# Rescheduling the w_down block-difference sums earlier, with a separate pool for the up-projection scratch tile

A Trainium2 kernel in Tile, reviewed for correctness before it was run.

## The reference

~~~python
import jax, jax.numpy as jnp
from jax import lax
import numpy as np
D_MODEL = 1024
BATCH = 1
SEQ = 512
DEPTH = 1
N_ATTN_HEADS = 8
HEAD_DIM = 64
ATTN_WIDTH = N_ATTN_HEADS * HEAD_DIM
CONV_GROUPS = 8
CONV_WIDTH = 512
CONV_K = 3
D_FF = 4 * D_MODEL
PLE_DIM = 256
Q_BLOCK = 128
EPS = 1e-6
SPLIT_SIZES = (ATTN_WIDTH, ATTN_WIDTH, ATTN_WIDTH, CONV_WIDTH, CONV_WIDTH, CONV_WIDTH, D_MODEL, D_MODEL)
SPLIT_POINTS = tuple(int(v) for v in np.cumsum(SPLIT_SIZES)[:-1])
D_IN = sum(SPLIT_SIZES)
kernel_name = 'hybrid_stickbreak_shortconv_block'
def rms_norm(x, g):
    xf = x.astype(jnp.float32)
    var = jnp.mean(xf * xf, axis=-1, keepdims=True)
    return (xf * lax.rsqrt(var + EPS) * g.astype(jnp.float32)).astype(x.dtype)
def stick_breaking_attention(q, k, v):
    b, h, s, dh = q.shape
    nblk = s // Q_BLOCK
    scale = dh ** -0.5
    kf = k.astype(jnp.float32)
    vf = v.astype(jnp.float32)
    q_blocks = q.reshape(b, h, nblk, Q_BLOCK, dh).transpose(2, 0, 1, 3, 4)
    key_pos = jnp.arange(s, dtype=jnp.int32)
    starts = jnp.arange(nblk, dtype=jnp.int32) * Q_BLOCK
    def block(args):
        qb, start = args
        z = jnp.einsum('bhqd,bhkd->bhqk', qb.astype(jnp.float32), kf) * scale
        q_pos = start + jnp.arange(Q_BLOCK, dtype=jnp.int32)
        causal = key_pos[None, :] < q_pos[:, None]
        log_beta = jax.nn.log_sigmoid(z)
        log_keep = jnp.where(causal, log_beta - z, 0.0)
        between = lax.cumsum(log_keep, axis=3, reverse=True) - log_keep
        w = jnp.where(causal, jnp.exp(log_beta + between), 0.0)
        return jnp.einsum('bhqk,bhkd->bhqd', w, vf)
    out = lax.map(block, (q_blocks, starts))
    return out.transpose(1, 2, 0, 3, 4).reshape(b, h, s, dh).astype(q.dtype)
def causal_depthwise_conv(u, w):
    c = u.shape[-1]
    return lax.conv_general_dilated(
        u, w[:, None, :].astype(u.dtype), window_strides=(1,),
        padding=((CONV_K - 1, 0),), dimension_numbers=('NWC', 'WIO', 'NWC'),
        feature_group_count=c)
def setup_inputs(seed: int = 0) -> dict:
    key = jax.random.key(seed)
    ks = jax.random.split(key, 20)
    f32 = jnp.float32
    def nrm(k, shape, fan_in):
        return jax.random.normal(k, shape, f32) * (fan_in ** -0.5)
    def gain(k, shape):
        return jnp.ones(shape, f32) + 0.05 * jax.random.normal(k, shape, f32)
    return {
        'x': jax.random.normal(ks[0], (BATCH, SEQ, D_MODEL), f32),
        'p': jax.random.normal(ks[1], (DEPTH, BATCH, SEQ, PLE_DIM), f32),
        'g_pre_mix': gain(ks[2], (DEPTH, D_MODEL)),
        'w_in': nrm(ks[3], (DEPTH, D_MODEL, D_IN), D_MODEL),
        'b_gate': 0.1 * jax.random.normal(ks[4], (DEPTH, 2 * D_MODEL), f32),
        'w_conv': nrm(ks[5], (DEPTH, CONV_K, CONV_WIDTH), CONV_K),
        'w_attn_out': nrm(ks[6], (DEPTH, ATTN_WIDTH, D_MODEL), ATTN_WIDTH),
        'w_conv_out': nrm(ks[7], (DEPTH, CONV_WIDTH, D_MODEL), CONV_WIDTH),
        'w_o': nrm(ks[8], (DEPTH, D_MODEL, D_MODEL), D_MODEL),
        'g_post_mix': gain(ks[9], (DEPTH, D_MODEL)),
        'g_pre_mlp': gain(ks[10], (DEPTH, D_MODEL)),
        'w_up': nrm(ks[11], (DEPTH, D_MODEL, D_FF), D_MODEL),
        'w_down': nrm(ks[12], (DEPTH, D_FF, D_MODEL), D_FF),
        'g_post_mlp': gain(ks[13], (DEPTH, D_MODEL)),
        'g_ple': gain(ks[14], (DEPTH, D_MODEL)),
        'w_ple_gate': nrm(ks[15], (DEPTH, D_MODEL, D_MODEL), D_MODEL),
        'w_ple_proj': nrm(ks[16], (DEPTH, PLE_DIM, D_MODEL), PLE_DIM),
    }
def reference(x, p, g_pre_mix, w_in, b_gate, w_conv, w_attn_out, w_conv_out, w_o,
              g_post_mix, g_pre_mlp, w_up, w_down, g_post_mlp, g_ple, w_ple_gate, w_ple_proj):
    bsz, seq, _ = x.shape
    for i in range(DEPTH):
        h = rms_norm(x, g_pre_mix[i])
        proj = h @ w_in[i]
        q, k, v, cb, cc, cu, ga, gc = jnp.split(proj, SPLIT_POINTS, axis=-1)
        def heads(t):
            return t.reshape(bsz, seq, N_ATTN_HEADS, HEAD_DIM).transpose(0, 2, 1, 3)
        o = stick_breaking_attention(heads(q), heads(k), heads(v))
        o = o.transpose(0, 2, 1, 3).reshape(bsz, seq, ATTN_WIDTH)
        y_attn = o @ w_attn_out[i]
        y_conv = (cb * causal_depthwise_conv(cc * cu, w_conv[i])) @ w_conv_out[i]
        gates = jax.nn.sigmoid(jnp.concatenate([ga, gc], axis=-1) + b_gate[i])
        gate_attn, gate_conv = jnp.split(gates, 2, axis=-1)
        mixed = (gate_attn * y_attn + gate_conv * y_conv) @ w_o[i]
        x = x + rms_norm(mixed, g_post_mix[i])
        h = rms_norm(x, g_pre_mlp[i])
        f = jnp.square(jax.nn.relu(h @ w_up[i])) @ w_down[i]
        x = x + rms_norm(f, g_post_mlp[i])
        ple_gate = jax.nn.sigmoid(rms_norm(x, g_ple[i]) @ w_ple_gate[i])
        x = x + ple_gate * (p[i] @ w_ple_proj[i])
    return x
_drawn_inputs = setup_inputs
def setup_inputs(seed=0):
    import zlib
    import numpy as np
    out = dict(_drawn_inputs(seed))
    spreads = {}
    factors = {'g_ple': 23.681}
    for name, (base, spread) in spreads.items():
        noise = np.random.default_rng([zlib.crc32(name.encode()), seed]).standard_normal(out[name].shape)
        drawn = base * np.exp(spread * noise) if base else spread * noise
        out[name] = __import__('jax').numpy.asarray(drawn.astype(out[name].dtype))
    for name, factor in factors.items():
        out[name] = (out[name] * factor).astype(out[name].dtype)
    return out
~~~

## The kernel before

This version passed the check below.

~~~python
from contextlib import ExitStack
import concourse.bass as bass
import concourse.tile as tile
from concourse import mybir
from concourse.masks import make_identity
from concourse._compat import with_exitstack
F32 = mybir.dt.float32
F32R = mybir.dt.float32r
BF16 = mybir.dt.bfloat16
AF = mybir.ActivationFunctionType
ALU = mybir.AluOpType
PE = mybir.EngineType.PE
SP = mybir.EngineType.SP
P = 128
S = 512
D = 1024
NT = S // P
NK = D // P
H = 8
DH = 64
FF = 4096
NJ = FF // P // 2
LATE = 150
EPS = 1e-6
CUTS = [[slice(0, 512), slice(512, 1024)]] * 3 + [[slice(0, 512), slice(512, 768), slice(768, 1024)]]
BLK = {3: (0, 512), 2: (512, 384), 0: (896, 128), 1: (1024, 256)}
WBLK = {0: (0, 512), 1: (512, 384), 3: (896, 128), 2: (1024, 256)}
@with_exitstack
def hybrid_block(ctx, tc, x, p, g_pre_mix, w_in, b_gate, w_conv, w_attn_out, w_conv_out, w_o,
                 g_post_mix, g_pre_mlp, w_up, w_down, g_post_mlp, g_ple, w_ple_gate, w_ple_proj, out):
    nc = tc.nc
    ctx.enter_context(tc.manual_schedule(engines={PE, SP}))
    x = x[0]
    out = out[0]
    p = p[0]
    w_in, w_conv, w_attn_out, w_conv_out = w_in[0], w_conv[0], w_attn_out[0], w_conv_out[0]
    w_o, w_up, w_down, w_pg, w_pp = w_o[0], w_up[0], w_down[0], w_ple_gate[0], w_ple_proj[0]
    big = ctx.enter_context(tc.tile_pool(name="big", bufs=16))
    wts = ctx.enter_context(tc.tile_pool(name="wts", bufs=13))
    raws = ctx.enter_context(tc.tile_pool(name="raws", bufs=4))
    tmp = ctx.enter_context(tc.tile_pool(name="tmp", bufs=7))
    gbp = ctx.enter_context(tc.tile_pool(name="gbp", bufs=2))
    one = ctx.enter_context(tc.tile_pool(name="one", bufs=1))
    sml = ctx.enter_context(tc.tile_pool(name="sml", bufs=8))
    psp = ctx.enter_context(tc.tile_pool(name="psp", bufs=8, space=bass.MemoryType.PSUM))
    sums = ctx.enter_context(tc.tile_pool(name="sums", bufs=1, space=bass.MemoryType.DRAM))
    def bigt(shape, dt=F32R, name="big"):
        return big.tile(shape, dt, tag="big", name=name)
    def bank():
        return psp.tile([P, 512], F32, tag="ps", name="ps")
    def tm(dt=F32):
        return tmp.tile([P, 512], dt, tag="tmp", name="tmp")
    def split(hi, lo, src):
        nc.scalar.copy(hi, src)
        nc.vector.tensor_tensor(lo, src, hi.bitcast(F32), op=ALU.subtract)
    def weights(loads, shape):
        raw = raws.tile(shape, F32, tag="raw", name="raw")
        for sel, src in loads(raw):
            nc.sync.dma_start(sel, src)
        lo = wts.tile(shape, F32R, tag="w", name="wlo")
        hi = wts.tile(shape, F32R, tag="w", name="whi")
        half = shape[1] // 2
        for sl in (slice(0, half), slice(half, 2 * half)):
            split(hi[:, sl], lo[:, sl], raw[:, sl])
        return hi, lo
    def w4(dt=F32):
        return wts.tile([P, 2, 512], dt, tag="w", name="w4")
    def wcols(w, c0):
        src = w[:, c0:c0 + P].rearrange("(k p) m -> p k m", p=P)
        return weights(lambda t: [(t, src)], [P, NK, P])
    def wrow(w, k):
        return weights(lambda t: [(t, w[k * P:(k + 1) * P, :])], [P, D])
    def mm3(ps, lh, ll, rh, rl, start, stop, onto=False):
        nc.tensor.matmul(ps, lh, rh, start=start, stop=False, skip_group_check=onto)
        nc.tensor.matmul(ps, lh, rl, start=False, stop=False, skip_group_check=onto)
        nc.tensor.matmul(ps, ll, rh, start=False, stop=stop, skip_group_check=onto)
    def proj(w, xs, nk=NK, k0=0):
        ps = bank()
        for k in range(nk):
            xh, xl = xs(k)
            mm3(ps, w[0][:, k0 + k], w[1][:, k0 + k], xh, xl, k == 0, k == nk - 1)
        return ps
    ident = one.tile([P, P], F32, name="ident")
    make_identity(nc, ident)
    mhalf = one.tile([P, 1], F32, name="mhalf")
    nc.gpsimd.memset(mhalf, -0.5)
    junk = one.tile([P, D], BF16, name="junk")
    cols = one.tile([P, 28], F32, name="cols")
    gcol = one.tile([P, NK], F32, name="gcol")
    def gain(g):
        t = gbp.tile([P, D], F32, tag="gb", name="gb")
        nc.sync.dma_start(t, g.broadcast_to([P, D]))
        return t
    def rstd_of(parts):
        ss = []
        for a in parts:
            s = sml.tile([P, 1], F32, tag="ss", name="ss")
            nc.scalar.activation(junk[:, 0:a.shape[-1]], a, AF.Square, scale=1.0 / 32.0, accum_out=s)
            ss.append(s)
        m = sml.tile([P, 1], F32, tag="ms", name="ms")
        if len(ss) == 1:
            nc.vector.tensor_scalar(m, ss[0], EPS, None, op0=ALU.add)
        else:
            nc.vector.scalar_tensor_tensor(m, ss[0], EPS, ss[1], op0=ALU.add, op1=ALU.add)
        r = sml.tile([P, 1], F32, tag="rs", name="rs")
        nc.gpsimd.tensor_tensor(r, m, mhalf, op=ALU.pow)
        return r
    def transposed2(dst, hn, t):
        tok = slice(t * P, (t + 1) * P)
        for g in range(2):
            ps = bank()
            for i in range(4):
                nc.tensor.transpose(ps[:, i * P:(i + 1) * P], hn[g][:, i * P:(i + 1) * P], ident)
            split(dst[0][g][:, :, tok], dst[1][g][:, :, tok], ps.rearrange("p (a b) -> p a b", b=P))
    def hpair(name):
        return ([bigt([P, 4, S], name=name + "h") for _ in range(2)],
                [bigt([P, 4, S], name=name + "l") for _ in range(2)])
    def mov(hp):
        return lambda k: (hp[0][k // 4][:, k % 4, :], hp[1][k // 4][:, k % 4, :])
    xin = [bigt([P, 2, D], F32, "xin") for _ in range(2)]
    vr = [bigt([P, 4, 512], F32, "vr") for _ in range(2)]
    vw = ([bigt([P, 4, 512], name="vh") for _ in range(2)], [bigt([P, 4, 512], name="vl") for _ in range(2)])
    def load_x(t):
        nc.sync.dma_start(xin[t // 2][:, t % 2, :], x[t * P:(t + 1) * P, :])
    def load_v(i):
        nc.sync.dma_start(vr[i // 2][:, 2 * (i % 2):2 * (i % 2) + 2, :],
                          w_in[i * 256:(i + 1) * 256, 1024:1536].rearrange("(k p) m -> p k m", p=P))
    def split_v(i):
        split(vw[0][i // 4][:, i % 4], vw[1][i // 4][:, i % 4], vr[i // 4][:, i % 4])
    load_x(0)
    grow = one.tile([8, P], F32, name="grow")
    nc.sync.dma_start(grow, g_pre_mix.rearrange("o (a b) -> (o a) b", b=P))
    load_x(1)
    for i in range(4):
        load_v(i)
    load_x(2)
    load_x(3)
    crow = one.tile([28, P], F32, name="crow")
    nc.sync.dma_start(crow[0:16, :], b_gate.rearrange("o (a b) -> (o a) b", b=P))
    nc.sync.dma_start(crow[16:28, :], w_conv.rearrange("o (a b) -> (o a) b", b=P))
    nc.scalar.activation(cols[:, 0:1], mhalf, AF.Sigmoid)
    warm = bank()
    def warmup(n):
        for _ in range(n):
            nc.tensor.transpose(warm[:, 0:P], ident, ident)
    h1 = hpair("h1")
    v2 = [bigt([P, 2, H, P], name="v2") for _ in range(2)]
    def head_scale(t, r):
        xt = xin[t // 2][:, t % 2, :]
        for hf in range(2):
            cs = slice(hf * 512, (hf + 1) * 512)
            done = nc.vector.tensor_scalar(xt[:, cs], xt[:, cs], r, None, op0=ALU.mult)
        return done
    def head_turn(t):
        xt = xin[t // 2][:, t % 2, :]
        ps = []
        for g in range(2):
            ps.append(bank())
            for i in range(4):
                k = 4 * g + i
                nc.tensor.transpose(ps[g][:, i * P:(i + 1) * P], xt[:, k * P:(k + 1) * P], ident)
        return ps
    def head_split(t, ps, ks):
        tok = slice(t * P, (t + 1) * P)
        for k in ks:
            g, i = k // 4, k % 4
            hi, lo = h1[0][g][:, i, tok], h1[1][g][:, i, tok]
            pk = ps[g][:, i * P:(i + 1) * P]
            nc.scalar.activation(hi, pk, AF.Copy, scale=gcol[:, k:k + 1])
            nc.vector.scalar_tensor_tensor(lo, pk, gcol[:, k:k + 1], hi.bitcast(F32), op0=ALU.mult, op1=ALU.subtract)
    def v_mm(t, ps, k):
        tok = slice(t * P, (t + 1) * P)
        mm3(ps, h1[0][k // 4][:, k % 4, tok], h1[1][k // 4][:, k % 4, tok],
            vw[0][k // 4][:, k % 4, :], vw[1][k // 4][:, k % 4, :], k == 0, k == NK - 1)
    def v_out(t, ps):
        split(v2[t // 2][:, t % 2, :, 0:DH], v2[t // 2][:, t % 2, :, DH:P], ps.rearrange("p (h d) -> p h d", d=DH))
    warmup(14)
    pc = bank()
    nc.tensor.transpose(pc[:, 0:8], grow, ident[0:8, 0:8])
    warmup(8)
    xs = [xin[t // 2][:, t % 2, :] for t in range(NT)]
    rs = {0: rstd_of([xs[0]])}
    nc.scalar.copy(gcol, pc[:, 0:8])
    scaled = head_scale(0, rs[0])
    with tc.issue_after(scaled.ins):
        rs[1] = rstd_of([xs[1]])
    ps0 = head_turn(0)
    head_split(0, ps0, range(0, 4))
    split_v(0)
    head_scale(1, rs[1])
    vps = [bank(), bank()]
    v_mm(0, vps[0], 0)
    ps1 = head_turn(1)
    split_v(1)
    head_split(1, ps1, range(0, 2))
    head_split(0, ps0, range(4, 6))
    head_split(1, ps1, range(2, 4))
    v_mm(0, vps[0], 1)
    for k in range(2):
        v_mm(1, vps[1], k)
    for k in range(2, NK):
        split_v(k)
        if k == 2:
            head_split(1, ps1, range(4, 6))
        if k == 3:
            for t in range(2):
                head_split(t, [ps0, ps1][t], range(6, 8))
        if k == 4:
            rs[2] = rstd_of([xs[2]])
            head_scale(2, rs[2])
        if k == 6:
            ps2 = head_turn(2)
        if k == 7:
            head_split(2, ps2, range(8))
            rs[3] = rstd_of([xs[3]])
            head_scale(3, rs[3])
        for t in range(2):
            v_mm(t, vps[t], k)
    for t in range(2):
        v_out(t, vps[t])
    for t in range(2, NT):
        ps = bank()
        for k in range(NK):
            if t == 2 and k == 4:
                head_split(3, head_turn(3), range(8))
            v_mm(t, ps, k)
        v_out(t, ps)
    pc = bank()
    nc.tensor.transpose(pc[:, 0:28], crow, ident[0:28, 0:28])
    nc.scalar.copy(cols, pc[:, 0:28])
    hx = mov(h1)
    wd = w_down.rearrange("(h j p) n -> j h p n", h=2, p=P)
    wsum = [sums.tile([P, 4, 2, 512], F32, name=f"wsum{i}") for i in range(NJ // 2)]
    unsaved = []
    def save_sums():
        while unsaved:
            dst, src = unsaved.pop(0)
            nc.sync.dma_start(dst, src)
    made = iter(range(NJ))
    def make_sums(eng=None):
        eng = eng or nc.gpsimd
        save_sums()
        j = next(made)
        q = []
        for h in range(2):
            t = w4()
            nc.sync.dma_start(t, wd[j][h].rearrange("p (c n) -> p c n", c=2))
            q += [t[:, 0], t[:, 1]]
        dst = wsum[j // 2][:, :, j % 2, :]
        o = [w4(), w4()]
        t1, t2, t3, t4 = (o[i // 2][:, i % 2] for i in range(4))
        for r, x_, y_ in ((t1, q[1], q[0]), (t2, q[3], t1), (t3, q[3], q[1]), (t4, q[2], t2)):
            eng.tensor_tensor(r, x_, y_, op=ALU.subtract)
        unsaved.extend([(dst[:, 0:2], o[0]), (dst[:, 2:4], o[1])])
    def proj_q(j):
        a, b = st = [bigt([P, 3, S], name="st") for _ in range(2)]
        ps = proj(wcols(w_in, j * P), hx)
        nc.scalar.copy(a[0:64, 0], ps[0:64])
        nc.vector.tensor_tensor(a[64:128, 0], ps[0:64], a[0:64, 0].bitcast(F32), op=ALU.subtract)
        nc.scalar.copy(b[64:128, 0], ps[64:128])
        nc.vector.tensor_tensor(b[0:64, 0], ps[64:128], b[64:128, 0].bitcast(F32), op=ALU.subtract)
        return st
    def proj_k(j, st):
        ps = proj(wcols(w_in, 512 + j * P), hx)
        for s_, r, o in ((st[0], slice(0, 64), slice(64, 128)), (st[1], slice(64, 128), slice(0, 64))):
            for d in (r, o):
                nc.scalar.copy(s_[d, 1], ps[r])
                nc.vector.tensor_tensor(s_[d, 2], ps[r], s_[r, 1].bitcast(F32), op=ALU.subtract)
    def scores(st):
        beta = bigt([P, 1280], F32, "beta")
        keep = bigt([P, 1280], F32, "keep")
        for group in ((3,), (2, 0), (1,)):
            ps = bank()
            base = BLK[group[0]][0]
            for qb in group:
                c0, n = BLK[qb]
                c0 -= base
                lhs = st[:, 0, qb * P:(qb + 1) * P]
                nc.tensor.matmul(ps[:, c0:c0 + n], lhs, st[:, 1, 0:n], start=True, stop=False)
                nc.tensor.matmul(ps[:, c0:c0 + n], lhs, st[:, 2, 0:n], start=False, stop=True)
            n = sum(BLK[qb][1] for qb in group)
            nc.scalar.activation(beta[:, base:base + n], ps[:, 0:n], AF.Sigmoid, scale=0.125)
            nc.scalar.activation(keep[:, base:base + n], ps[:, 0:n], AF.Sigmoid, scale=-0.125)
        for qb in (3, 2, 0, 1):
            c0, n = BLK[qb]
            dg = slice(c0 + n - P, c0 + n)
            for t_, fill in ((beta, 0.0), (keep, 1.0)):
                nc.gpsimd.affine_select(t_[:, dg], t_[:, dg], pattern=[[-1, P]], compare_op=ALU.is_gt,
                                        fill=fill, base=0, channel_multiplier=1)
            kr = keep[:, c0:c0 + n][:, ::-1]
            nc.vector.tensor_tensor_scan(kr, kr, kr, 1.0, op0=ALU.mult, op1=ALU.bypass)
            nc.vector.tensor_tensor(beta[:, c0:c0 + n - 1], beta[:, c0:c0 + n - 1], keep[:, c0 + 1:c0 + n],
                                    op=ALU.mult)
        return beta
    def wtrans(w):
        wh = bigt([P, 1280], name="wth")
        wl = bigt([P, 1280], name="wtl")
        for group in ((0,), (1, 3), (2,)):
            ps = bank()
            base = WBLK[group[0]][0]
            n = 0
            for kb in group:
                c0 = WBLK[kb][0] - base
                for qb in range(kb, NT):
                    o = BLK[qb][0] + kb * P
                    nc.tensor.transpose(ps[:, c0 + (qb - kb) * P:c0 + (qb - kb + 1) * P], w[:, o:o + P], ident)
                n += WBLK[kb][1]
            split(wh[:, base:base + n], wl[:, base:base + n], ps[:, 0:n])
        return wh, wl
    oy_h = [bigt([P, 4, S], name="oyh") for _ in range(2)]
    oy_l = [bigt([P, 4, S], name="oyl") for _ in range(2)]
    def av(h, wt, of):
        ps = bank()
        for kb in range(NT):
            c0, n = WBLK[kb]
            lhs = v2[kb // 2][:, kb % 2, h, :]
            for i in range(2):
                nc.tensor.matmul(ps[:, kb * P:S], lhs, wt[i][:, c0:c0 + n], start=(kb == 0 and i == 0),
                                 stop=(kb == NT - 1 and i == 1))
        r, o = (slice(0, 64), slice(64, 128)) if h % 2 == 0 else (slice(64, 128), slice(0, 64))
        sh = tm()
        nc.scalar.copy(sh[r], ps[o])
        nc.vector.tensor_tensor(of[r], ps[r], sh[r], op=ALU.add)
        if h % 2 == 1:
            split(oy_h[0][:, h // 2], oy_l[0][:, h // 2], of)
    def conv_c(c):
        ps = proj(wcols(w_in, 2048 + c * P), hx)
        ct = tm()
        nc.scalar.copy(ct, ps)
        return ct
    def conv_u(c, ct):
        ps = proj(wcols(w_in, 2560 + c * P), hx)
        nc.vector.tensor_tensor(ct, ct, ps, op=ALU.mult)
        y = tm()
        wc = [cols[:, 16 + i * 4 + c:17 + i * 4 + c] for i in range(3)]
        nc.vector.tensor_scalar(y, ct, wc[2], None, op0=ALU.mult)
        for i, d in ((1, 1), (0, 2)):
            nc.vector.scalar_tensor_tensor(y[:, d:S], ct[:, 0:S - d], wc[i], y[:, d:S], op0=ALU.mult, op1=ALU.add)
        return y
    def conv_b(c, y):
        ps = proj(wcols(w_in, 1536 + c * P), hx)
        nc.vector.tensor_tensor(y, ps, y, op=ALU.mult)
        split(oy_h[1][:, c], oy_l[1][:, c], y)
    def gate(j, which):
        ps = proj(wcols(w_in, 3072 + 1024 * which + j * P), hx)
        sg = tm()
        nc.scalar.activation(sg, ps, AF.Sigmoid, bias=cols[:, 8 * which + j:8 * which + j + 1])
        return sg
    with tc.high_priority(-LATE):
        make_sums(nc.vector)
    st = proj_q(0)
    with tc.high_priority(-LATE):
        make_sums(nc.vector)
    proj_k(0, st)
    ct = conv_c(0)
    sg = [None, None]
    for j in range(4):
        wa = scores(st[0])
        wb = scores(st[1])
        y = conv_u(j, ct)
        conv_b(j, y)
        ta = wtrans(wa)
        if j < 3:
            st = proj_q(j + 1)
        else:
            sg[0] = gate(0, 0)
        tb = wtrans(wb)
        if j < 3:
            proj_k(j + 1, st)
        else:
            sg[1] = gate(0, 1)
        of = tm()
        with tc.high_priority(-LATE):
            make_sums(nc.vector)
        av(2 * j, ta, of)
        av(2 * j + 1, tb, of)
        if j < 3:
            ct = conv_c(j + 1)
    m_h = [bigt([P, 4, S], name="mh") for _ in range(2)]
    m_l = [bigt([P, 4, S], name="ml") for _ in range(2)]
    xr = [bigt([P, 2, D], F32, "xr") for _ in range(2)]
    pf = bigt([P, NT, 256], F32, "pf")
    pt = bigt([P, 4, S], name="pt")
    wpl = bigt([P, 2, D], name="wpl")
    wph = bigt([P, 2, D], name="wph")
    wpr = bigt([P, 2, D], F32, "wpr")
    def oyc(part):
        return lambda k: (oy_h[part][:, k, :], oy_l[part][:, k, :])
    for j in range(NK):
        if j > 1:
            make_sums()
        sa, sc = sg if j == 0 else (next_gate if j == 1 else gate(j, 0), gate(j, 1))
        def two(t, j=j):
            return [(t[:, 4 * i:4 * i + 4], w[:, j * P:(j + 1) * P].rearrange("(k p) m -> p k m", p=P))
                    for i, w in ((1, w_conv_out), (0, w_attn_out))]
        wo2 = weights(two, [P, NK, P])
        save_sums()
        py = proj(wo2, oyc(1), 4, 4)
        nc.vector.tensor_tensor(sc, sc, py, op=ALU.mult)
        if j == 0:
            next_gate = gate(1, 0)
        py = proj(wo2, oyc(0), 4, 0)
        nc.vector.tensor_tensor(sa, sa, py, op=ALU.mult)
        nc.vector.tensor_tensor(sa, sa, sc, op=ALU.add)
        split(m_h[j // 4][:, j % 4], m_l[j // 4][:, j % 4], sa)
        if j == 3:
            for t in range(NT):
                nc.sync.dma_start(xr[t // 2][:, t % 2, :], x[t * P:(t + 1) * P, :])
        if j == 6:
            nc.sync.dma_start(pf, p[0].rearrange("(t p) d -> p t d", p=P))
            nc.sync.dma_start(wpr, w_pp.rearrange("(k p) m -> p k m", p=P))
            split(wph, wpl, wpr)
        if j == 7:
            for kk in range(2):
                ps = bank()
                for t in range(NT):
                    nc.tensor.transpose(ps[:, t * P:(t + 1) * P], pf[:, t, kk * P:(kk + 1) * P], ident)
                split(pt[:, kk], pt[:, 2 + kk], ps)
    def rows(nk, stat, w, tail, chain):
        acc = {}
        held = {}
        for k in range(nk):
            if nk == NK and k == 0:
                make_sums()
            if nk == NK and k == 3:
                save_sums()
            wk = wrow(w, k)
            if k >= nk - tail:
                held[k] = wk
                continue
            sh, sl = stat(k)
            for t in range(NT):
                tok = slice(t * P, (t + 1) * P)
                for hf in range(2):
                    if k == 0:
                        acc[t, hf] = bank()
                    cs = slice(hf * 512, (hf + 1) * 512)
                    mm3(acc[t, hf], sh[:, tok], sl[:, tok], wk[0][:, cs], wk[1][:, cs], k == 0, False)
        for t in range(NT):
            tok = slice(t * P, (t + 1) * P)
            for hf in range(2):
                cs = slice(hf * 512, (hf + 1) * 512)
                for k in range(nk - tail, nk):
                    sh, sl = stat(k)
                    wk = held[k]
                    mm3(acc[t, hf], sh[:, tok], sl[:, tok], wk[0][:, cs], wk[1][:, cs], False, k == nk - 1)
            chain(t, [acc[t, 0], acc[t, 1]])
    def residual1(xt, c, gpost, gnext):
        r = rstd_of([c])
        nc.vector.scalar_tensor_tensor(c, c, r, gpost, op0=ALU.mult, op1=ALU.mult)
        nc.vector.tensor_tensor(xt, xt, c, op=ALU.add)
        r2 = rstd_of([xt])
        nc.vector.scalar_tensor_tensor(c, xt, r2, gnext, op0=ALU.mult, op1=ALU.mult)
        return [c[:, 0:512], c[:, 512:1024]]
    def residual(xt, accs, gpost, gnext):
        r = rstd_of(accs)
        for hf in range(2):
            cs = slice(hf * 512, (hf + 1) * 512)
            y = tm()
            nc.vector.scalar_tensor_tensor(y, accs[hf], r, gpost[:, cs], op0=ALU.mult, op1=ALU.mult)
            nc.vector.tensor_tensor(xt[:, cs], xt[:, cs], y, op=ALU.add)
        r2 = rstd_of([xt])
        hn = []
        for hf in range(2):
            cs = slice(hf * 512, (hf + 1) * 512)
            y = tm()
            nc.vector.scalar_tensor_tensor(y, xt[:, cs], r2, gnext[:, cs], op0=ALU.mult, op1=ALU.mult)
            hn.append(y)
        return hn
    gpm = gain(g_post_mix)
    gml = gain(g_pre_mlp)
    hn1 = {}
    h2 = hpair("h2")
    hf = [bigt([P, 2, 4, 256], F32, "hf") for _ in range(2)]
    x1s = [sums.tile([P, 2, D], F32, name=f"x1s{i}") for i in range(2)]
    pps = [sums.tile([P, 2, D], F32, name=f"pps{i}") for i in range(2)]
    def turn2(t):
        tok = slice(t * P, (t + 1) * P)
        for g in range(2):
            ps = bank()
            for i in range(4):
                nc.tensor.transpose(ps[:, i * P:(i + 1) * P], hn1[t][g][:, i * P:(i + 1) * P], ident)
            p3 = ps.rearrange("p (a b) -> p a b", b=P)
            split(h2[0][g][:, :, tok], h2[1][g][:, :, tok], p3)
            nc.scalar.copy(hf[t // 2][:, g, :, (t % 2) * P:(t % 2 + 1) * P], p3)
    def chain1(t, accs):
        hn1[t] = residual(xr[t // 2][:, t % 2, :], accs, gpm, gml)
        if t % 2 == 1:
            nc.scalar.dma_start(x1s[t // 2], xr[t // 2])
        if t > 1:
            turn2(t - 2)
    rows(NK, lambda k: (m_h[k // 4][:, k % 4], m_l[k // 4][:, k % 4]), w_o, 4, chain1)
    make_sums()
    pp = [bigt([P, 2, D], F32, "pp") for _ in range(2)]
    for t in range(NT):
        tok = slice(t * P, (t + 1) * P)
        for h_ in range(2):
            cs = slice(h_ * 512, (h_ + 1) * 512)
            ps = bank()
            for kk in range(2):
                mm3(ps, pt[:, kk, tok], pt[:, 2 + kk, tok], wph[:, kk, cs], wpl[:, kk, cs], kk == 0, kk == 1)
            nc.scalar.copy(pp[t // 2][:, t % 2, cs], ps)
            if (t, h_) == (1, 0):
                turn2(2)
        if t % 2 == 1:
            nc.scalar.dma_start(pps[t // 2], pp[t // 2])
    af = [bigt([P, 4, S], F32, "af") for _ in range(8)]
    def relu2(c, ps):
        r = tm()
        nc.scalar.activation(r, ps, AF.Relu)
        nc.vector.scalar_tensor_tensor(af[c // 4][:, c % 4], ps, 0.0, r, op0=ALU.max, op1=ALU.mult)
    hm = mov(h2)
    FIRST = 2
    wu, ups = {}, {}
    for half in range(2):
        ns = slice(half * 256, (half + 1) * 256)
        for c in (0, NJ):
            if half == 0:
                wu[c] = wcols(w_up, c * P)
                ups[c] = bank()
            for k in range(NK):
                xh, xl = hm(k)
                mm3(ups[c][:, ns], wu[c][0][:, k], wu[c][1][:, k], xh[:, ns], xl[:, ns], k == 0, k == NK - 1)
            if half == 0 and c == 0:
                turn2(3)
            if half == 1:
                relu2(c, ups[c])
    f11, f21, f12, f22 = hf[0][:, 0], hf[0][:, 1], hf[1][:, 0], hf[1][:, 1]
    nc.vector.tensor_tensor(f11, f12, f11, op=ALU.subtract)
    nc.vector.tensor_tensor(f12, f22, f12, op=ALU.subtract)
    nc.vector.tensor_tensor(f22, f22, f11, op=ALU.subtract)
    nc.vector.tensor_tensor(f21, f21, f22, op=ALU.subtract)
    rt = {}
    for n, f in ((6, f22), (7, f12), (4, f21)):
        both = bigt([P, 2, 4, 256], name="tb")
        rt[n] = both[:, 0], both[:, 1]
        split(*rt[n], f)
    for n, r, c in ((1, 0, 0), (2, 1, 0), (3, 1, 1), (5, 0, 1)):
        cs = slice(c * 256, (c + 1) * 256)
        rt[n] = h2[0][r][:, :, cs], h2[1][r][:, :, cs]
    def quarter(m, n, g):
        return af[g + 4 * n][:, :, m * 256:(m + 1) * 256]
    up_s, up_ps, ct = {}, {}, {}
    def up_load(c):
        r = []
        for h in range(2):
            raw = raws.tile([P, NK, P], F32, tag="raw", name="raw")
            nc.sync.dma_start(raw, w_up[:, (c + h * NJ) * P:(c + h * NJ + 1) * P].rearrange("(k p) m -> p k m", p=P))
            r.append(raw)
        a11, a12, a21, a22 = r[0][:, 0:4], r[0][:, 4:8], r[1][:, 0:4], r[1][:, 4:8]
        def both(lo_n, hi_n, src):
            lo, hi = (wts.tile([P, NK, P], F32R, tag="w", name="us") for _ in range(2))
            split(hi, lo, src)
            up_s[c, lo_n] = hi[:, 0:4], lo[:, 0:4]
            up_s[c, hi_n] = hi[:, 4:8], lo[:, 4:8]
        both(1, 2, r[0])
        s1 = tm().rearrange("p (k m) -> p k m", m=P)
        nc.vector.tensor_tensor(s1, a21, a22, op=ALU.add)
        nc.vector.tensor_tensor(a21, a11, a21, op=ALU.subtract)
        nc.vector.tensor_tensor(a11, s1, a11, op=ALU.subtract)
        nc.vector.tensor_tensor(a12, a12, a11, op=ALU.subtract)
        both(6, 3, r[0])
        both(7, 4, r[1])
        one_ = wts.tile([P, 2, 4, P], F32R, tag="w", name="us1")
        split(one_[:, 0], one_[:, 1], s1)
        up_s[c, 5] = one_[:, 0], one_[:, 1]
    def up_mm(c, n):
        onto = n in (6, 5, 3, 4)
        key = {6: 1, 5: 1, 3: 1, 4: 7}.get(n, n)
        if not onto:
            up_ps[c, n] = bank()
        ps = up_ps[c, key][:, 0:256]
        sh, sl = up_s[c, n]
        th, tl = rt[n]
        for k in range(4):
            mm3(ps, sh[:, k], sl[:, k], th[:, k], tl[:, k], k == 0 and not onto, k == 3, onto)
        if n == 1:
            ct[c] = [tm(), tm()]
            nc.scalar.copy(ct[c][0][:, 0:256], ps)
        c11, c12, c21, c22 = (ct[c][i // 2][:, 256 * (i % 2):256 * (i % 2) + 256] for i in range(4))
        if n == 2:
            nc.vector.tensor_tensor(c11, ps, c11, op=ALU.add)
        elif n == 6:
            nc.scalar.copy(c21, ps)
        elif n == 7:
            nc.scalar.copy(c22, ps)
        elif n == 5:
            nc.vector.tensor_tensor(c22, ps, c22, op=ALU.add)
        elif n == 4:
            nc.vector.tensor_tensor(c21, ps, c21, op=ALU.add)
        elif n == 3:
            nc.scalar.copy(c12, ps)
            for h in range(2):
                nc.scalar.activation(ct[c][h], ct[c][h], AF.Relu)
                nc.scalar.activation(af[c // 4 + 4 * h][:, c % 4], ct[c][h], AF.Square)
            if c % 4 == 3:
                g = c // 4
                nc.vector.tensor_tensor(quarter(1, 0, g), quarter(1, 0, g), quarter(1, 1, g), op=ALU.add)
    for c in range(1, FIRST):
        for h in range(2):
            relu2(c + h * NJ, proj(wcols(w_up, (c + h * NJ) * P), hm))
    split(*rt[5], f11)
    order = sorted((7 * c + 2 * i, c, n) for c in range(FIRST, NJ) for i, n in enumerate((1, 2, 6, 7, 5, 4, 3)))
    up_load(FIRST)
    for _, c, n in order:
        if n == 6 and c + 1 < NJ:
            up_load(c + 1)
            if c in (4, 8):
                make_sums(nc.vector)
            if c in (6, 10):
                save_sums()
        up_mm(c, n)
    gpl = gain(g_post_mlp)
    gle = gain(g_ple)
    NI = NJ // 2
    ORDER = (1, 2, 6, 7, 5, 3, 4)
    LEFT = {1: (0, 0), 2: (0, 1), 6: (0, 0), 7: (0, 0), 5: (1, 0), 3: (0, 1), 4: (1, 1)}
    RIGHT = {1: (0, 0), 2: (1, 0), 3: (1, 1)}
    MADE = {5: 0, 6: 1, 7: 2, 4: 3}
    tiles, stat = {}, {}
    def load_t(n, i):
        raw = raws.tile([P, 2, 512], F32, tag="raw", name="raw")
        if n in RIGHT:
            r, c = RIGHT[n]
            r0 = r * FF // 2 + i * 2 * P
            src = w_down[r0:r0 + 2 * P, c * 512:(c + 1) * 512].rearrange("(k p) n -> p k n", p=P)
        else:
            src = wsum[i][:, MADE[n]]
        nc.sync.dma_start(raw, src)
        lo, hi = w4(F32R), w4(F32R)
        split(hi, lo, raw)
        for u in range(2):
            tiles[n, 2 * i + u] = hi[:, u], lo[:, u]
    def load_s(n, g):
        if (n, g) == (1, 0):
            hi, lo = (wts.tile([P, 4, 256], F32R, tag="w", name="s0") for _ in range(2))
        else:
            both = bigt([P, 2, 4, 256], name="sb")
            hi, lo = both[:, 0], both[:, 1]
        split(hi, lo, quarter(*LEFT[n], g))
        for v in range(4):
            stat[n, 4 * g + v] = hi[:, v], lo[:, v]
        a11, a12 = quarter(0, 0, g), quarter(0, 1, g)
        if n == 1:
            nc.vector.tensor_tensor(a11, quarter(1, 0, g), a11, op=ALU.subtract)
        elif n == 2:
            nc.vector.tensor_tensor(a12, a12, a11, op=ALU.subtract)
        elif n == 6:
            nc.vector.tensor_tensor(a11, quarter(1, 1, g), a11, op=ALU.subtract)
    back = {}
    xr2 = lambda t: back['x', t // 2][:, t % 2, :]
    def reload(name, src):
        for i in range(2):
            back[name, i] = bigt([P, 2, D], F32, name)
            nc.sync.dma_start(back[name, i], src[i])
    cx = {}
    hn2 = {}
    h3 = []
    acc = {}
    def chain2(t):
        hn2[t] = residual1(xr2(t), cx[t].rearrange("p a b -> p (a b)"), gpl, gle)
    def done(n, t):
        ps = acc[n, t]
        if n == 1:
            cx[t] = w4()
            cx[t + 2] = w4()
            nc.scalar.copy(cx[t][:, 0], ps)
        elif n == 2:
            nc.vector.tensor_tensor(cx[t][:, 0], ps, cx[t][:, 0], op=ALU.add)
        elif n == 6:
            nc.scalar.copy(cx[t + 2][:, 0], ps)
        elif n == 5:
            nc.scalar.copy(cx[t + 2][:, 1], ps)
            nc.scalar.copy(cx[t][:, 1], ps)
            nc.vector.tensor_tensor(cx[t + 2][:, 1], acc[7, t], cx[t + 2][:, 1], op=ALU.add)
        elif n == 3:
            nc.vector.tensor_tensor(cx[t][:, 1], ps, cx[t][:, 1], op=ALU.add)
        elif n == 4:
            nc.vector.tensor_tensor(cx[t + 2][:, 0], ps, cx[t + 2][:, 0], op=ALU.add)
    pgw = {}
    def load_pg(k):
        wl, wh = bigt([P, 2, D], name="pgl"), bigt([P, 2, D], name="pgh")
        for kk in range(2):
            pgw[k + kk] = (wh[:, kk], wl[:, kk])
            raw = raws.tile([P, D], F32, tag="raw", name="raw")
            nc.sync.dma_start(raw, w_pg[(k + kk) * P:(k + kk + 1) * P, :])
            split(wh[:, kk], wl[:, kk], raw)
    def turn(t):
        if not h3:
            h3.extend(hpair("h3"))
        transposed2(h3, hn2[t], t)
    plan_t = [(n, i) for n in ORDER for i in range(NI)]
    plan_s = [(n, g) for n in ORDER for g in range(4)]
    AFTER = {(7, 0): lambda: reload('x', x1s), (4, 6): lambda: reload('p', pps), (3, 7): lambda: chain2(0), (4, 1): lambda: chain2(1), (4, 2): lambda: load_pg(0),
             (4, 4): lambda: load_pg(2), (4, 5): lambda: turn(0)}
    nt = ns = 0
    for n, i in plan_t:
        while ns < min(len(plan_s), plan_s.index((n, i // 2)) + 3):
            load_s(*plan_s[ns])
            ns += 1
        while nt < min(len(plan_t), plan_t.index((n, i)) + 4):
            load_t(*plan_t[nt])
            nt += 1
        for t in range(2):
            if i == 0:
                acc[n, t] = acc[{6: 1, 5: 6, 4: 7}[n], t] if n in (6, 5, 4) else bank()
            ts = slice(t * P, (t + 1) * P)
            for j in (2 * i, 2 * i + 1):
                sh, sl = stat[n, j]
                th, tl = tiles[n, j]
                mm3(acc[n, t], sh[:, ts], sl[:, ts], th, tl, j == 0 and n in (1, 2, 7, 3),
                    j == NJ - 1, n in (6, 5, 4))
            if i == NI - 1:
                done(n, t)
        if (n, i) in AFTER:
            AFTER[n, i]()
    turn(1)
    for t in range(2, NT):
        chain2(t)
        for k in range(2 * t, 2 * t + 2):
            pgw[k] = wrow(w_pg, k)
    def gated(t, cs, ps):
        n = cs.stop - cs.start
        sg = tm()[:, 0:n]
        nc.scalar.activation(sg, ps, AF.Sigmoid)
        nc.vector.tensor_tensor(sg, sg, back['p', t // 2][:, t % 2, cs], op=ALU.mult)
        nc.vector.tensor_tensor(sg, sg, xr2(t)[:, cs], op=ALU.add)
        nc.sync.dma_start(out[t * P:(t + 1) * P, cs], sg)
    def pg_mm(ps, t, cs, k):
        tok = slice(t * P, (t + 1) * P)
        mm3(ps, h3[0][k // 4][:, k % 4, tok], h3[1][k // 4][:, k % 4, tok],
            pgw[k][0][:, cs], pgw[k][1][:, cs], k == 0, k == NK - 1)
    top = [(t, cs, bank()) for t in range(2) for cs in CUTS[0]]
    for half in range(2):
        for t in range(2):
            for k in range(4 * half, 4 * half + 4):
                for t_, cs, ps in top[2 * t:2 * t + 2]:
                    pg_mm(ps, t, cs, k)
            if (half, t) == (1, 1):
                turn(2)
            if (half, t) == (1, 0):
                for args in top[:2]:
                    gated(*args)
    turn(3)
    for args in top[2:]:
        gated(*args)
    for t in range(2, NT):
        for cs in CUTS[t]:
            ps = bank()[:, 0:cs.stop - cs.start]
            for k in range(NK):
                pg_mm(ps, t, cs, k)
            gated(t, cs, ps)
_INS = ['x', 'p', 'g_pre_mix', 'w_in', 'b_gate', 'w_conv', 'w_attn_out', 'w_conv_out', 'w_o', 'g_post_mix',
        'g_pre_mlp', 'w_up', 'w_down', 'g_post_mlp', 'g_ple', 'w_ple_gate', 'w_ple_proj']
_OUTS = [((1, 512, 1024), 'float32')]
def kernel(**inputs):
    import numpy as _np
    import concourse.bacc as _bacc
    import concourse.tile as _tile
    from concourse import mybir as _mybir
    from concourse.bass_utils import run_bass_kernel_spmd as _run
    nc = _bacc.Bacc("TRN2", target_bir_lowering=False, num_devices=1, dynamic_dma_scratch_size=1024)
    arrays, args = {}, []
    for name in _INS:
        a = _np.ascontiguousarray(inputs[name])
        arrays[f"in_{name}_dram"] = a
        args.append(nc.dram_tensor(f"in_{name}_dram", a.shape, _mybir.dt.from_np(a.dtype), kind="ExternalInput").ap())
    for i, (shape, dtype) in enumerate(_OUTS):
        dt = _mybir.dt.from_np(_np.dtype(dtype))
        args.append(nc.dram_tensor(f"out_{i}_dram", shape, dt, kind="ExternalOutput").ap())
    with _tile.TileContext(nc) as tc:
        hybrid_block(tc, *args)
    r = _run(nc, [arrays], core_ids=[0])
    got = tuple(r.results[0][f"out_{i}_dram"] for i in range(len(_OUTS)))
    return got[0]
~~~

## The change

The change takes the last two `make_sums` steps out of the Strassen-style up-projection loop and runs them earlier on GpSimd, one in the output-mixing loop and one in the `w_o` row loop. VectorE then has less to do while the up-projection runs. The operands of the first Strassen column, `up_load(FIRST)`, are fetched ahead of the remaining plain columns so that they are ready when TensorE reaches them. The scratch `s1` gets its own two-slot pool, paid for by cutting `tmp` from seven slots to five, so it no longer queues behind other temporaries.

~~~diff
--- before.py
+++ after.py
@@ -37,9 +37,10 @@
     w_o, w_up, w_down, w_pg, w_pp = w_o[0], w_up[0], w_down[0], w_ple_gate[0], w_ple_proj[0]
     big = ctx.enter_context(tc.tile_pool(name="big", bufs=16))
     wts = ctx.enter_context(tc.tile_pool(name="wts", bufs=13))
     raws = ctx.enter_context(tc.tile_pool(name="raws", bufs=4))
-    tmp = ctx.enter_context(tc.tile_pool(name="tmp", bufs=7))
+    tmp = ctx.enter_context(tc.tile_pool(name="tmp", bufs=5))
+    s1p = ctx.enter_context(tc.tile_pool(name="s1p", bufs=2))
     gbp = ctx.enter_context(tc.tile_pool(name="gbp", bufs=2))
     one = ctx.enter_context(tc.tile_pool(name="one", bufs=1))
     sml = ctx.enter_context(tc.tile_pool(name="sml", bufs=8))
     psp = ctx.enter_context(tc.tile_pool(name="psp", bufs=8, space=bass.MemoryType.PSUM))
@@ -386,9 +387,9 @@
     wpr = bigt([P, 2, D], F32, "wpr")
     def oyc(part):
         return lambda k: (oy_h[part][:, k, :], oy_l[part][:, k, :])
     for j in range(NK):
-        if j > 1:
+        if j > 0:
             make_sums()
         sa, sc = sg if j == 0 else (next_gate if j == 1 else gate(j, 0), gate(j, 1))
         def two(t, j=j):
             return [(t[:, 4 * i:4 * i + 4], w[:, j * P:(j + 1) * P].rearrange("(k p) m -> p k m", p=P))
@@ -419,11 +420,11 @@
     def rows(nk, stat, w, tail, chain):
         acc = {}
         held = {}
         for k in range(nk):
-            if nk == NK and k == 0:
+            if k in (0, 2):
                 make_sums()
-            if nk == NK and k == 3:
+            if k in (1, 3):
                 save_sums()
             wk = wrow(w, k)
             if k >= nk - tail:
                 held[k] = wk
@@ -553,9 +554,9 @@
             split(hi, lo, src)
             up_s[c, lo_n] = hi[:, 0:4], lo[:, 0:4]
             up_s[c, hi_n] = hi[:, 4:8], lo[:, 4:8]
         both(1, 2, r[0])
-        s1 = tm().rearrange("p (k m) -> p k m", m=P)
+        s1 = s1p.tile([P, 4, P], F32, tag="s1", name="s1")
         nc.vector.tensor_tensor(s1, a21, a22, op=ALU.add)
         nc.vector.tensor_tensor(a21, a11, a21, op=ALU.subtract)
         nc.vector.tensor_tensor(a11, s1, a11, op=ALU.subtract)
         nc.vector.tensor_tensor(a12, a12, a11, op=ALU.subtract)
@@ -595,21 +596,18 @@
                 nc.scalar.activation(af[c // 4 + 4 * h][:, c % 4], ct[c][h], AF.Square)
             if c % 4 == 3:
                 g = c // 4
                 nc.vector.tensor_tensor(quarter(1, 0, g), quarter(1, 0, g), quarter(1, 1, g), op=ALU.add)
+    up_load(FIRST)
+    save_sums()
     for c in range(1, FIRST):
         for h in range(2):
             relu2(c + h * NJ, proj(wcols(w_up, (c + h * NJ) * P), hm))
     split(*rt[5], f11)
     order = sorted((7 * c + 2 * i, c, n) for c in range(FIRST, NJ) for i, n in enumerate((1, 2, 6, 7, 5, 4, 3)))
-    up_load(FIRST)
     for _, c, n in order:
         if n == 6 and c + 1 < NJ:
             up_load(c + 1)
-            if c in (4, 8):
-                make_sums(nc.vector)
-            if c in (6, 10):
-                save_sums()
         up_mm(c, n)
     gpl = gain(g_post_mlp)
     gle = gain(g_ple)
     NI = NJ // 2
~~~

## The check

The check is the build for the chip, then a run in the instruction-level simulator with its race detector on. The run must end, and the outputs must be finite and agree with the reference within bounds. The ways it can end:

A. it passes
B. a data race: two accesses to the same memory (SBUF, PSUM or DRAM) that nothing orders, a PSUM bank conflict among them
C. a semaphore race: a wait that different increments can meet, or an increment or clear that is not ordered with a wait and can change what the wait sees
D. deadlock or hang: instructions wait on each other for ever, whether the build finds the cycle, the simulator stops, or the run times out
E. NaN or inf turns up in an output or on the way
F. wrong values: finite, but they differ from the reference by more than the check allows
G. a read of memory that was never written or still holds another tile's data, or an access out of bounds
H. the build refuses the kernel: no space, an operand or instruction that the hardware rules do not allow, or a check of the builder such as low-precision accumulation
I. the chip stops the program with an error

## The review, before the run

**Number of sums.** `made = iter(range(NJ))` with NJ = 16 must be drained exactly. One call too many raises StopIteration; one too few leaves part of a `wsum` tile unwritten.
- Old count: 2 + 4 (attention) + 6 (`j > 1`) + 1 (`k == 0`) + 1 (after `rows`) + 2 (`c in (4, 8)`) = 16.
- New count: 2 + 4 + 7 (`j > 0`) + 2 (`k in (0, 2)`) + 1 = 16.
- `rows` is called once, so dropping `nk == NK` changes nothing.

**Saves.** `make_sums` flushes before it adds. Further flushes follow each `wo2`, come at `k in (1, 3)`, and come after `up_load(FIRST)`. That last one stores the sixteenth pair, so nothing stays in `unsaved`. The `wsum` loads in `load_t` come later on the same SP program, and Tile tracks the DRAM tiles.

**Slots of `w` (13), with SP and PE in program order.**
- At j = 1 the new sum adds four tiles. With `wo2(0)`, `gate(1,0)`, `gate(1,1)` and `wo2(1)` that makes 12.
- At k = 0 and k = 2, each save on SP waits only for GpSimd work whose loads are earlier on SP. The `o` tiles come before the next `wrow` pair in tag order, so no save waits for a later load.
- In the tail, the held rows 4 to 7 take 8 slots and the final sum takes 4, which is 12 as before.
- After the tail the order is sum (4), `wu[0]` and `wu[NJ]` (4), `up_load(2)` (7), then columns 1 and 17 (4). Once the two source tiles are consumed, 2 + 4 + 7 = 13 fits. Column 1 takes the slots freed by the save. Column 17 takes those freed by the `half == 1` matmuls, which precede it on PE.
- `up_load(3)` follows columns 1 and 17. The (1,2) pair of column 2 is free after `up_mm(2, 2)`, so the old steady state is unchanged, and it no longer carries the extra sums.

**Raw slots (4).** `up_load(2)` uses the buffers of `wrow` 6 and 7, and columns 1 and 17 follow. Each is released by splits whose destination slots come earlier in the order.

**Five `tmp` slots; the place that deserves the least trust.**
- In `chain1`, `hn1[0]` and `hn1[1]` hold four slots when t = 2. The fifth serves `y`, then `y`, then `hn1[2][0]`. `hn1[2][1]` must wait for `turn2(0)`, which is written after it.
- `turn2(0)` does not depend on that tile. PE reaches it after the t = 2 matmuls; its inputs are written, and its banks come from `acc[0, *]`, already consumed by `residual`. VectorE is not in the manual schedule, so the wait does not hold PE.
- At t = 3 the same argument holds with `turn2(1)`. `turn2(2)` and `turn2(3)` come before the first `relu2` write.
- Attention at j = 3 needs `sg[0]`, `sg[1]`, `sh`, `of` and a second `sh`: five at most, and the first `sh` can be reused.
- In the up loop, `ct[c]` takes two slots with two columns overlapping. `(4, 1)` sorts at 28, after `(2, 3)` at 26, so the peak is five, and column 2 is then released by its own Square.

**`s1`.** `[P, 4, P]` fp32 is 2 KiB, the same as a `tmp` slot, so 5 + 2 slots fit where 7 did. Two buffers suffice: each is read by `a11 = s1 - a11` and by the split into `one_`, whose slot precedes the next column's tiles. The shape matches `a21` and `a22`.

**Overwritten operands.** `split(*rt[5], f11)` overwrites part of `h2`. It still follows the plain columns that read `h2`, and `up_load` touches only raws, `s1` and `w`.

**PSUM and numerics.** PE order, bank use and accumulation flags are unchanged. The two moved sums do the same fp32 subtractions on GpSimd, which already made the others; they touch only SBUF.

**Races.** The moved calls use tiles tracked by Tile, with no hand-written semaphore. The chained subtractions in `make_sums` are the same as before.

Chances: A 92%, B 1%, C 0.5%, D 3.5%, E 0.5%, F 1%, G 0.5%, H 1%, I 0%.

Forecast: A

## The result

The version passed the check.

## An earlier try

An earlier version of this change produced NaN or inf:

~~~text
NonfiniteError: wsum7_420 has 65536 nan elements, 50%
~~~

From that version to this one:

~~~diff
--- before.py
+++ after.py
@@ -598,6 +598,7 @@
                 g = c // 4
                 nc.vector.tensor_tensor(quarter(1, 0, g), quarter(1, 0, g), quarter(1, 1, g), op=ALU.add)
     up_load(FIRST)
+    save_sums()
     for c in range(1, FIRST):
         for h in range(2):
             relu2(c + h * NJ, proj(wcols(w_up, (c + h * NJ) * P), hm))
~~~

## Which parts matter

Each of these was run through the same check:

- the change without its part at lines 390 to 390 (from `if j > 1:`) of the kernel before: produced NaN or inf ("NonfiniteError: wsum7_420 has 65536 nan elements, 50%")
- the change without its part at lines 423 to 425 (from `if nk == NK and k == 0:`) of the kernel before: produced NaN or inf ("NonfiniteError: wsum7_420 has 65536 nan elements, 50%")

## Why

**Sixteen sums, each made once.** `made = iter(range(NJ))` with NJ = 16 must be used up exactly.
- Two calls come before the attention loop, making sums 0 and 1.
- One call per attention trip makes 2 to 5.
- `if j > 0:` gives seven calls over j = 1 to 7, making 6 to 12.
- `if k in (0, 2):` in the single call of `rows` makes 13 and 14.
- The call after `rows` makes 15.

The two calls removed from the up-projection loop are therefore replaced by one new call in each of two places. Two runs decide this. Without the `j > 0` part, and without the `rows` part, the total is fifteen and sum 15 is never made. Both runs ended with "NonfiniteError: wsum7_420 has 65536 nan elements, 50%".

The numbers fit. `wsum7` holds sums 14 and 15, and `load_t` reads `wsum[i][:, MADE[n]]`, which is 128 × 2 × 512 = 131072 elements. The `j % 2 == 1` half is 65536. One call too many would exhaust the iterator at `next(made)`; not run.

**Sixteen sums, each stored.** `make_sums` only appends its two stores to `unsaved`, and a later `save_sums()` issues them. For sums 0 to 4 that is the next `make_sums`, which begins with a flush. Sums 5 to 14 go out at the `save_sums()` after a `wo2` or at `k in (1, 3)`. Sum 15 comes after all of these and has no successor.

In the kernel before, `if c in (6, 10):` issued the last flush, and the change deletes that line. The `save_sums()` after `up_load(FIRST)` takes its place. The earlier try lacked that one line and gave the same message: sum 15 was computed in SBUF but never reached DRAM. The call stands before every `load_t`, SP follows program order, and Tile tracks the DRAM tile, so each load waits for its store.

**No cycle through SP.** At the new flush, SP waits for the GpSimd subtractions of sum 15. Their source loads and their `o` tiles come earlier in the code, so nothing they need stands behind the flush.

**Five `tmp` slots.** In `chain1` at t = 2, `hn1[0]` and `hn1[1]` hold four slots and the fifth goes to `hn1[2][0]`.
- The waiter is the write of `hn1[2][1]`, inside `residual`. The holder is `hn1[0]`.
- The holder's readers, the transposes of `turn2(0)`, stand after the waiter in code order. They do not need the waiter: their operands are written, and their banks come from accumulators `residual` has already read.
- VectorE is outside `manual_schedule(engines={PE, SP})`, and PE needs nothing that stands behind the waiter on VectorE to issue these transposes.

In the up loop, column c runs over keys 7c to 7c + 12, so column c + 2 starts only after column c's last product has been issued.

**`s1` and the early `up_load`.** `[P, 4, P]` fp32 is 2 KiB, the size of a `tmp` slot, so 5 + 2 replaces 7. `up_load` issues no PE work and does not write `h2`. `split(*rt[5], f11)`, which overwrites part of `h2`, still follows the plain columns that read it.

**Not settled.** No run isolates the pool sizes, the `s1p` pool or the place of `up_load(FIRST)`. The pass shows only that they work together. Whether fewer than five `tmp` slots would deadlock is not run, and no timing is shown.

## On a chip

The sums go out to DRAM and come back by DMA. The Trainium skill's DMA page says that sharing a queue does not order two DMAs, so correctness on a chip rests on the completion waits Tile emits, and no chip run is shown. The skill's SBUF page says GpSimd instructions that read SBUF contend with VectorE instructions that have two SBUF inputs, so whether moving the sums to GpSimd saves time is also open.

## The review in hindsight

The forecast was right. Two steps decided it: the count "2 + 4 + 7 (`j > 0`) + 2 (`k in (0, 2)`) + 1 = 16", and the remark that the flush after `up_load(FIRST)` "stores the sixteenth pair, so nothing stays in `unsaved`". The two runs with a part left out confirm the first, and the earlier try confirms the second. The review also said that one call too few "leaves part of a `wsum` tile unwritten", which is what those runs reported.

It gave the least trust to the five `tmp` slots and put its largest failing chance on a deadlock. The runs shown do not test that place separately. The failures on record all came from the count and the flush. The review's slot argument agrees with the code and the pass, and no real flaw is visible in it. Its remark that GpSimd "already made the others" is too wide: `make_sums(nc.vector)` makes the first six sums on VectorE in both versions.

## What to carry to other kernels

When work that is produced in numbered steps and stored by a deferred flush is moved between loops, count the steps over every trip before and after. Then find the flush that follows the last step. Here one missing step and one missing flush gave the same report, half of one DRAM read as NaN, so that report alone does not say which of the two is absent. Deleting a loop branch can delete the only remaining flush along with the work that was meant to move.
